# A change to a kernel

A Trainium2 kernel in raw Bass. Each change is traced through the code before it is run; then its result is given, and at the end why.

## The inputs

From the reference program:

~~~python
D_MODEL = 1024
BATCH = 1
SEQ = 1024
DEPTH = 1
CHUNK = 64
HEAD_DIM = 64
SB_HEADS = D_MODEL // 4 // HEAD_DIM
SB_WIDTH = SB_HEADS * HEAD_DIM
SB_BLOCK = 128
LRU_WIDTH = D_MODEL // 2
LRU_BLOCKS = 8
LRU_BLOCK_DIM = LRU_WIDTH // LRU_BLOCKS
LRU_C = 8.0
CONV_WIDTH = 4
SWA_HEADS = D_MODEL // 4 // HEAD_DIM
SWA_KV_HEADS = 2
SWA_GROUP = SWA_HEADS // SWA_KV_HEADS
SWA_WIDTH = SWA_HEADS * HEAD_DIM
SWA_KV_WIDTH = SWA_KV_HEADS * HEAD_DIM
WINDOW = 128
WINDOW_CHUNKS = WINDOW // CHUNK
REL_BUCKETS = 32
REL_MAX_DIST = 128
D_MIX = SB_WIDTH + LRU_WIDTH + SWA_WIDTH
D_IN = 3 * SB_WIDTH + 2 * LRU_WIDTH + SWA_WIDTH + 2 * SWA_KV_WIDTH
D_FF = 4 * D_MODEL
EPS = 1e-6
NEG_INF = -1e30
kernel_name = "hymba_style_sb_rglru_swa_encoder"
_drawn_inputs = setup_inputs
def setup_inputs(seed: int = 0) -> dict:
    key = jax.random.key(seed)
    ks = jax.random.split(key, 20)
    f32 = jnp.float32
    L = DEPTH
    def nrm(k, shape, scale):
        return jax.random.normal(k, shape, f32) * scale
    def gain(k, shape):
        return 1.0 + 0.05 * jax.random.normal(k, shape, f32)
    a0 = jax.random.uniform(ks[10], (L, LRU_WIDTH), f32, 0.9, 0.999)
    return {
        "x": jax.random.normal(ks[0], (BATCH, SEQ, D_MODEL), f32),
        "g_pre_mix": gain(ks[1], (L, D_MODEL)),
        "w_in": nrm(ks[2], (L, D_MODEL, D_IN), D_MODEL ** -0.5),
        "conv_w": nrm(ks[3], (L, CONV_WIDTH, LRU_WIDTH), CONV_WIDTH ** -0.5),
        "conv_b": nrm(ks[4], (L, LRU_WIDTH), 0.01),
        "lru_wa": nrm(ks[5], (L, LRU_BLOCKS, LRU_BLOCK_DIM, LRU_BLOCK_DIM), LRU_BLOCK_DIM ** -0.5),
        "lru_ba": nrm(ks[6], (L, LRU_WIDTH), 0.01),
        "lru_wx": nrm(ks[7], (L, LRU_BLOCKS, LRU_BLOCK_DIM, LRU_BLOCK_DIM), LRU_BLOCK_DIM ** -0.5),
        "lru_bx": nrm(ks[8], (L, LRU_WIDTH), 0.01),
        "lru_lambda": jnp.log(a0) - jnp.log1p(-a0),
        "swa_sinks": nrm(ks[9], (L, SWA_HEADS), 0.5),
        "rel_bias": nrm(ks[11], (REL_BUCKETS, SWA_HEADS), 0.5),
        "g_group": gain(ks[12], (L, D_MIX)),
        "w_out": nrm(ks[13], (L, D_MIX, D_MODEL), D_MIX ** -0.5),
        "g_post_mix": gain(ks[14], (L, D_MODEL)),
        "g_pre_mlp": gain(ks[15], (L, D_MODEL)),
        "w_ff_in": nrm(ks[16], (L, D_MODEL, D_FF), D_MODEL ** -0.5),
        "w_ff_out": nrm(ks[17], (L, D_FF, D_MODEL), D_FF ** -0.5),
        "g_post_mlp": gain(ks[18], (L, D_MODEL)),
    }
def setup_inputs(seed=0):
    import zlib
    import numpy as np
    out = dict(_drawn_inputs(seed))
    spreads = {}
    factors = {'lru_ba': 41.591, 'lru_bx': 29.392, 'swa_sinks': 200.0}
    for name, (base, spread) in spreads.items():
        noise = np.random.default_rng([zlib.crc32(name.encode()), seed]).standard_normal(out[name].shape)
        drawn = base * np.exp(spread * noise) if base else spread * noise
        out[name] = __import__('jax').numpy.asarray(drawn.astype(out[name].dtype))
    for name, factor in factors.items():
        out[name] = (out[name] * factor).astype(out[name].dtype)
    return out
~~~

## The kernel

This version passes the check below. Parts that the changes do not touch are left out, as marked.

~~~python
import math
from contextlib import ExitStack
import numpy as np
import concourse.bass as bass
from concourse import mybir
F32 = mybir.dt.float32
F32R = mybir.dt.float32r
U32 = mybir.dt.uint32
ALU = mybir.AluOpType
ACT = mybir.ActivationFunctionType
AX_X = mybir.AxisListType.X
P = 128
BANK = 512
S = 1024
D = 1024
# ... lines 16 to 27 left out
TOK = S // P
KD = D // P
HALVES = S // BANK
GRANULE = 256
IN_COLS = [768, 1024, 1280, 1536, 0, 256, 1792, 2048, 512]
N_IN = len(IN_COLS)
WARM_UP = 26
OUT_K = 4
N_OUT = 4
CHUNK_FF = 1024
STAGES = 2 * DFF // CHUNK_FF
PRODUCTS = 7
P1, P2, P6, P5, P7, P3, P4 = range(PRODUCTS)
FRESH = (P1, P2, P5, P4)
A_SLOTS, B_SLOTS = 3, 4
COLUMNS = {"g_pre_mix": KD, "g_pre_mlp": KD, "g_group": KD, "conv_w": CONV_WIDTH * LRU_TILES,
# ... lines 44 to 54 left out
def encoder_layer(nc, x, w_in, lru_wa, lru_wx, swa_sinks, rel_bias, w_out, g_post_mix, w_ff_in,
                  w_ff_out, g_post_mlp, onehot, x_turned, columns, out):
    h_dram = nc.dram_tensor("h_spill", [S, D], F32, kind="Internal").ap()
    rel_dram = nc.dram_tensor("rel_row", [4, REL_SPAN + 1], F32, kind="Internal").ap()
    with ExitStack() as ctx:
        K = 1024
        base = (nc.sbuf_base + 31) // 32 * 32
        ACT_AT, W_AT, STAGE_AT, Y_AT, X_AT, WORK_AT, CONST_AT = (
            base, base + 64 * K, base + 96 * K, base + 104 * K, base + 136 * K,
            base + 176 * K, base + 200 * K)
        cursor = [CONST_AT]
        def at(name, shape, offset, dt=F32):
            return nc.alloc_sbuf_tensor_at(name, shape, dt, offset=offset)
# ... lines 68 to 71 left out
        def sem(name):
            return ctx.enter_context(nc.semaphore(name))
        act_hi = at("act_hi", [P, KD, S], ACT_AT, F32R)
        act_lo = at("act_lo", [P, KD, S], ACT_AT + 32 * K, F32R)
        xt = at("xt", [P, KD, S], ACT_AT + 32 * K)
        vtok = at("vtok", [P, TOK, 256], ACT_AT)
        cvtok = at("cvtok", [P, TOK, P], ACT_AT + 8 * K)
        cvshift = at("cvshift", [P, TOK, P], ACT_AT + 12 * K)
        sb_w = at("sb_w", [P, 4, S], ACT_AT + 16 * K)
        sb_r = (at("sb_r0", [P, S], ACT_AT + 32 * K), at("sb_r1", [P, S], ACT_AT + 36 * K),
                at("sb_r2", [P, S], X_AT + 32 * K))
        sb_mask = at("sb_mask", [P, S], X_AT + 36 * K)
        win_sq = at("win_sq", [P, 2, S], ACT_AT + 40 * K)
        x_again = at("x_again", [P, 4, D], ACT_AT + 16 * K)
        y_early = at("y_early", [P, 4, D], ACT_AT + 48 * K)
        f11 = at("f11", [P, 4, BANK], WORK_AT)
        f12 = at("f12", [P, 4, BANK], WORK_AT + 8 * K)
        f21 = at("f21", [P, 4, BANK], WORK_AT + 16 * K)
        f22 = at("f22", [P, 4, BANK], ACT_AT + 24 * K)
        ut = (at("ut0", [P, KD, BANK], X_AT + 16 * K), at("ut1", [P, KD, BANK], ACT_AT + 48 * K))
        h_back = (at("h_back0", [P, 4, D], X_AT + 16 * K), at("h_back1", [P, 4, D], ACT_AT + 48 * K))
        a_sum = at("a_sum", [P, 4, BANK], W_AT)
        junk_late = at("junk_late", [P, D], W_AT)
        b_op = at("b_op", [P, B_SLOTS, 2, 2, BANK], W_AT + 8 * K, F32R)
        a_op = at("a_op", [P, A_SLOTS, 2, 2, BANK], ACT_AT, F32R)
# ... lines 97 to 103 stand in the diff
        stage = at("stage", [P, 2, 1024], STAGE_AT)
        y = at("y", [P, TOK, D], Y_AT)
# ... lines 106 to 112 stand in the diff
        ident = const("ident", P)
        ones = const("ones", 1)
        rs_row = const("rs_row", S)
        bias_band = const("bias_band", 4 * P)
        columns_c = const("columns_c", sum(COLUMNS.values()))
# ... lines 118 to 139 left out
        gate_w = work[:, 5, :].rearrange("p (m c f) -> p m c f", m=2, c=LRU_TILES)
        onehot_c = work[0:REL_BUCKETS, 0, 0:REL_SPAN + 1]
        rel_row = work[0:4, 1, 0:REL_SPAN + 1]
        flip = work[0:CHUNK, 3, 0:P]
        rel_slide = work[0:CHUNK, 2, 0:4 * P].rearrange("p (h k) -> p h k", h=4)
        ps = ctx.enter_context(nc.psum_tensor("ps", [P, 8, BANK], F32))
        wt_slots = (work[:, 4, :], work[:, 5, :], rs_row)
        win_p = (work[:, 1, :], work[:, 3, :], sb_w[:, 2, :], sb_w[:, 3, :])
# ... lines 148 to 153 left out
        w_hi_ready, w_lo_ready = sem("w_hi_ready"), sem("w_lo_ready")
# ... lines 155 to 185 left out
        row_copied, grp_rstd = sem("row_copied"), sem("grp_rstd")
        sq_summed = sem("sq_summed")
        grp_sq, grp_sum, grp_var, grp_rs0, mix_hi, mix_lo = (
            sem("grp_sq"), sem("grp_sum"), sem("grp_var"), sem("grp_rs0"),
# ... lines 190 to 197 stand in the diff
        a_hi_ready, a_lo_ready, b_hi_ready, b_lo_ready = (
            sem("a_hi_ready"), sem("a_lo_ready"), sem("b_hi_ready"), sem("b_lo_ready"))
        half_done, product_done = sem("half_done"), sem("product_done")
        act_evicted, dve_evicted = sem("act_evicted"), sem("dve_evicted")
# ... lines 202 to 220 left out
        ck_t, cv_t = xr[:, 8, :], xr[:, 9, :]
        o_t = [work[:, 0, :], work[:, 1, :], *[xr[:, 4 + c, :] for c in range(LRU_TILES)],
               work[:, 2, :], work[:, 3, :]]
        def w_slot(t, slot, kind):
# ... lines 225 to 231 stand in the diff
        def h_rows(i):
            return y[:, i, :] if i < 6 else gained_rows(i)
        DVE_TURNS = (5, 7, 9, 11)
        def turned_bank(t):
            return t if t < 4 else 4 + t % 4
        def turns_off(eng, t):
            by_dve = sum(u <= t for u in DVE_TURNS)
            eng.wait_ge(ut_by_act, t + 1 - by_dve)
            if by_dve:
                eng.wait_ge(ut_by_dve, by_dve)
        def turn_off(eng, t):
            by_dve = sum(u <= t for u in DVE_TURNS)
            if t in DVE_TURNS:
                eng.wait_ge(ut_by_dve, by_dve)
            else:
                eng.wait_ge(ut_by_act, t + 1 - by_dve)
        OUT_ORDER = ((0, 2), (1, 2), (0, 3), (1, 3)) + tuple((s, g) for s in range(2, TOK)
                                                             for g in (2, 3))
        def mixed(i):
            return added_to(2 * TOK + 2 * (OUT_ORDER.index((i, 3)) + 1))
# ... lines 252 to 261 left out
        def slot_free(eng, g):
            if 2 <= g < N_IN + 2:
                eng.wait_ge(proj_ready, 4 * (g - 1))
            elif g >= N_IN + 2:
                eng.wait_ge(y_ready, banks_out(g - 1 - N_IN))
# ... lines 267 to 293 left out
        N_PRODUCTS = PRODUCTS * STAGES
        def halves(s, i):
            return 2 * (PRODUCTS * s + i) + 2
# ... lines 297 to 302 left out
        def act_reads(n):
            count = 0
            for s, i in (divmod(m, PRODUCTS) for m in range(n)):
                if i in (P1, P6, P5, P7) and (s % 2 == 0 or s == 1):
                    count += 2
            return count
        def dve_reads(n):
            count = 0
            for s, i in (divmod(m, PRODUCTS) for m in range(n)):
                if i in (P2, P3, P4, P7):
                    count += 2
                if s % 2 and s > 1 and i in (P1, P6, P5, P7):
                    count += 2
            return count
        F_ORDER = ("f11", "f22", "f12", "f21")
        def f_count(s, name):
            return 4 * (s // 2) + F_ORDER.index(name) + 1
        IN_SUMS = ("T2", "S2", "T3", "S3", "S4", "T4", "T1")
        SUMS = (IN_SUMS, ("S1", *IN_SUMS))
        def sum_count(s, name):
            if name == "T1":
# ... lines 324 to 326 left out
            if s == 0 and name == "T2":
# ... lines 328 to 331 left out
        def _(sp):
            def half_granule(dst, src, piece, slot):
                if not (isinstance(piece, int) and piece < 2):
                    sp.wait_ge(w_lo_ready, piece - 1)
                sp.dma_start(dst, src).then_inc(stage_loaded[slot], 16)
# ... lines 337 to 386 left out
            for g in range(2, N_IN):
                load_in(g, w_in[0], IN_COLS[g])
            for n in range(2):
                load_out(N_IN + n, w_out[0], (2 * P, 4 * P), 512 * n)
            load_out(N_IN + 2, w_out[0], (0, 6 * P), 0)
            load_out(N_IN + 3, w_out[0], (0, 6 * P), 512)
# ... lines 393 to 397 left out
            sp.dma_start(rs_row[:, :], g_post_mix.partition_broadcast(P)).then_inc(rows_loaded, 16)
            sp.wait_ge(mix_lo, KD)
            sp.wait_ge(grp_sq, KD)
            for i in range(4):
                sp.dma_start(work[:, i, :], x[0, P * (i + 4):P * (i + 5), :])\
                    .then_inc(xb_loaded[1], 16)
            def block_of(s, i, j):
                at_chunk = CHUNK_FF * (s // 2)
                if s % 2:
                    rows, cols = at_chunk + BANK * i, BANK * j
                    w = w_ff_out[0]
                else:
                    rows, cols = BANK * i, at_chunk + BANK * j
                    w = w_ff_in[0]
                return w[rows:rows + BANK, cols:cols + BANK].rearrange("(k p) n -> p k n", p=P)
            sp.wait_ge(w_ready, HEADS)
# ... lines 414 to 422 stand in the diff
                sp.wait_ge(h_ready, i + 1)
                sp.dma_start(h_dram[P * i:P * (i + 1), :], y[:, i, :]).then_inc(h_stored[i], 16)
            sp.wait_ge(rows_loaded, 16)
            sp.dma_start(rs_row[:, :], g_post_mlp.partition_broadcast(P)).then_inc(rows_loaded, 16)
            for s in range(1, STAGES):
                sp.wait_ge(b_lo_ready, halves(s - 1, P7))
                sp.dma_start(wq12[:, :, :], block_of(s, 0, 1)).then_inc(wq_loaded[1], 16)
                sp.wait_ge(sums_ready, sum_count(s - 1, "T4"))
                sp.dma_start(wq11[:, :, :], block_of(s, 0, 0)).then_inc(wq_loaded[0], 16)
                sp.wait_ge(b_lo_ready, halves(s - 1, P3))
                sp.dma_start(wq22[:, :, :], block_of(s, 1, 1)).then_inc(wq_loaded[3], 16)
                sp.wait_ge(b_lo_ready, halves(s - 1, P4))
                sp.dma_start(wq21[:, :, :], block_of(s, 1, 0)).then_inc(wq_loaded[2], 16)
            for i in range(TOK):
                sp.wait_ge(h_stored[i], 16)
            sp.wait_ge(a_lo_ready, halves(STAGES - 2, P4))
# ... lines 439 to 446 left out
        def _(pool):
# ... lines 448 to 465 left out
            for c in range(LRU_TILES):
                g = xr[:, 4 + c, :]
                poly = work[:, 4, :]
# ... lines 469 to 471 left out
                after(nc.gpsimd.tensor_tensor(poly, g, g, ALU.mult))
                after(nc.gpsimd.tensor_scalar(poly, poly, 0.044715, 1.0, ALU.mult, ALU.add))
                nc.gpsimd.tensor_tensor(poly, poly, g, ALU.mult).then_inc(gelu_poly, 1)
# ... lines 475 to 483 left out
            sum_squares(0, [work[:, c, :] for c in range(LRU_TILES)])
# ... lines 485 to 495 left out
                    .then_inc(beta_masked, 1)
            for n in range(HEADS):
                if n == 2 * SUM_UNIT - 2:
                    sum_squares(1, [win_sq[:, 0, :], win_sq[:, 1, :]])
# ... lines 500 to 507 stand in the diff
                nc.gpsimd.tensor_tensor(gained_rows(i), y[:, i, :], rs_row[:, :],
                                        ALU.mult).then_inc(y_gain_done, 1)
        @block.tensor
        def _(pe):
# ... lines 512 to 518 left out
            def first_granule(half):
                whi, wlo = w_slot(w_hi, 0, "in"), w_slot(w_lo, 0, "in")
                toks = slice(BANK * half, BANK * (half + 1))
                for k in range(KD):
                    pe.wait_ge(u_lo_ready, KD * half + k + 1)
                    if half == 0 and k % 2 == 0:
                        pe.wait_ge(w_lo_ready if k % 4 else quarter_lo, k // 4 + 1)
                    for n in range(2):
                        cols = slice(P * n, P * (n + 1))
                        mm = three_passes(ps[:, proj_bank(0, n, half), :],
                                          (whi[:, k, cols], wlo[:, k, cols]),
                                          (act_hi[:, k, toks], act_lo[:, k, toks]),
                                          k == 0, k == KD - 1, True)
                        if k == KD - 1:
                            mm.then_inc(proj_ready, 1)
            def feature_major(g, n, half):
                whi, wlo = w_slot(w_hi, g % 2, "in"), w_slot(w_lo, g % 2, "in")
                for k in range(KD):
                    cols = slice(P * n, P * (n + 1))
                    toks = slice(BANK * half, BANK * (half + 1))
                    mm = three_passes(ps[:, proj_bank(g, n, half), :],
                                      (whi[:, k, cols], wlo[:, k, cols]),
                                      (act_hi[:, k, toks], act_lo[:, k, toks]),
                                      k == 0, k == KD - 1)
# ... lines 543 to 584 left out
            def window_scores(h):
# ... lines 586 to 591 left out
                elif h == 2:
                    pe.wait_ge(proj_copied, 4 * N_IN - 1)
                    pe.wait_ge(grp_var, 1)
                else:
                    pe.wait_ge(proj_copied, 4 * N_IN)
# ... lines 597 to 612 left out
            for g in range(1, N_IN):
                pe.wait_ge(w_lo_ready, 2 * (g + 1))
                for half in range(HALVES):
                    for n in range(2):
# ... lines 617 to 636 left out
                        if f == 4 * N_IN - 2:
                            pe.wait_ge(proj_copied, 4 * N_IN - 3)
# ... lines 639 to 729 left out
            def recurrent_out(n, ks=range(OUT_K)):
                g, s = divmod(n, TOK)
                if s == 0 and ks[0] == 0:
                    pe.wait_ge(w_lo_ready, 2 * (N_IN + g + 1))
# ... lines 734 to 783 left out
            def turn_hidden_inputs(ts):
                for t in ts:
                    half, k = divmod(t, KD)
# ... lines 787 to 789 left out
                    elif t < 8:
                        pe.wait_ge(y_added, added_to(Y0))
                    else:
                        turn_off(pe, t - 4)
# ... lines 794 to 798 left out
            for e, (s, g) in enumerate(OUT_ORDER):
# ... lines 800 to 802 left out
                if s == 0:
                    pe.wait_ge(w_lo_ready, 2 * (N_IN + g + 1))
                for i, k in enumerate((2, 0)):
                    pe.wait_ge(mix_lo, 6 + 2 * i)
                    if n + i >= N_EARLY + 4:
                        pe.wait_ge(y_added, added_to(n + i - 3))
                    token_major((N_IN + g) % 2, act_hi, act_lo, s, (k, k + 1), bank_out(n + i),
                                first=k, last=k + 1).then_inc(y_ready, 1)
                if e == 0:
                    group_sums(2, 0, work[:, 4, :])
# ... lines 813 to 826 left out
            def product(s, i):
                n = PRODUCTS * s + i
                last = n == N_PRODUCTS - 1
                for kk in range(2):
                    pe.wait_ge(a_lo_ready, 2 * n + kk + 1)
                    pe.wait_ge(b_lo_ready, 2 * n + kk + 1)
                    if kk == 0 and n >= 2:
                        if act_reads(n - 1):
# ... lines 835 to 848 stand in the diff
                    if kk == 0:
                        mm.then_inc(half_done, 1)
                if last:
                    for t in range(4):
# ... lines 853 to 856 left out
            for s in range(STAGES):
                for i in range(PRODUCTS):
                    if s == 0 and i == P2:
# ... lines 860 to 862 left out
        def _(act):
# ... lines 864 to 877 left out
            def squares(i, junk, rows=None):
                if n_squares[0]:
                    act.wait_ge(sumsq_ready, n_squares[0])
                n_squares[0] += 1
                nc.scalar.activation(junk, y[:, i, :] if rows is None else rows, ACT.Square,
                                     accum_out=sumsq[:, i:i + 1]).then_inc(sumsq_ready, 1)
            def first_rsqrt(cols, used):
# ... lines 885 to 888 left out
                after(nc.scalar.activation(ln_var[:, cols], sumsq[:, cols], ACT.Ln,
                                           scale=1.0 / D, bias=eps_c[:, :]))
                nc.scalar.activation(rs0[:, cols], ln_var[:, cols], ACT.Exp, scale=-0.5)\
                    .then_inc(rs0_ready, 1)
            def spread_copy():
                act.wait_ge(rs_spread, 1)
                for half in range(2):
                    ins = nc.scalar.copy(rs_row[:, BANK * half:BANK * (half + 1)],
# ... lines 897 to 1067 left out
            for n in range(HEADS):
# ... lines 1069 to 1083 left out
                if n == SPLIT_HEADS[0]:
                    split_hi(N_IN + 1, (N_IN + 1) % 2)
                if n == SPLIT_HEADS[1]:
                    split_hi(N_IN + 2, N_IN % 2)
# ... lines 1088 to 1092 left out
            for k in range(2):
                round_group(k, k)
            for n in range(2):
                nc.scalar.activation(work[:, 4 + n, :], o_t[n], ACT.Square).then_inc(grp_sq, 1)
            split_hi(N_IN + 3, (N_IN + 1) % 2)
            group_rsqrt(2)
            def mix_squares(i):
                act.wait_ge(y_added, mixed(i))
                squares(i, work[:, 5, :])
            def mix_root(j):
                tiles = MIX_SETS[j]
                first_rsqrt(slice(tiles[0], tiles[-1] + 1), 1)
            def scaled(i):
                if i < 6:
                    act.wait_ge(h_stored[i], 16)
                else:
                    act.wait_ge(h_ready, i + 1)
                nc.scalar.activation(h_rows(i), y[:, i, :], ACT.Copy, scale=norm_x[:, i:i + 1])\
                    .then_inc(hn_ready, 1)
            def turned(ts):
                for t in ts:
                    half, k = divmod(t, KD)
                    act.wait_ge(xt_ready, t + 1)
                    nc.scalar.activation(ut[half][:, k, :], ps[:, turned_bank(t), :], ACT.Copy,
                                         scale=g_pre_mlp_c[:, k:k + 1]).then_inc(ut_by_act, 1)
            def scaled_squares(i):
                squares(i, h_rows(i), h_rows(i))
            def a_source(s, i, kk):
                ks = slice(2 * kk, 2 * kk + 2)
                if s % 2:
                    if i in (P1, P2, P4):
                        name, t = {P1: ("f11", f11), P2: ("f12", f12), P4: ("f22", f22)}[i]
                        act.wait_ge(f_ready, f_count(s, name))
                    else:
                        name, t = {P6: ("S2", f11), P5: ("S1", f21), P7: ("S3", a_sum),
                                   P3: ("S4", f12)}[i]
                        act.wait_ge(sums_ready, sum_count(s, name))
                    return t[:, ks, :]
                if i in (P1, P2, P4):
                    first = 4 * (i != P1) + 2 * kk
                    half = int(i == P4)
                    if s == 0:
                        turns_off(act, KD * half + first + 1)
                    return ut[half][:, first:first + 2, :]
                if i == P5:
                    act.wait_ge(sums_ready, 3)
                    return ut[1][:, ks, :]
                name, t = {P6: ("S2", a_sum), P7: ("S3", f21), P3: ("S4", a_sum)}[i]
                act.wait_ge(sums_ready, sum_count(s, name))
                return t[:, ks, :]
            def b_source(s, i, kk):
                ks = slice(2 * kk, 2 * kk + 2)
                if i in (P1, P2, P3):
                    block, t = {P1: (0, wq11), P2: (2, wq21), P3: (3, wq22)}[i]
                    act.wait_ge(wq_loaded[block], 16 * (s + 1))
                else:
                    name, t = {P6: ("T2", wq11), P5: ("T1", w_sum), P7: ("T3", wq12),
                               P4: ("T4", wq21)}[i]
                    act.wait_ge(sums_ready, sum_count(s, name))
                return t[:, ks, :]
            def round_a(n, kk):
                half = 2 * n + kk
                src = a_source(*divmod(n, PRODUCTS), kk)
                if half >= A_SLOTS:
                    half_read(act, half - A_SLOTS)
                nc.scalar.copy(a_op[:, (half + 2) % A_SLOTS, 0], src).then_inc(a_hi_ready, 1)
            def round_b(n, kk):
                half = 2 * n + kk
                src = b_source(*divmod(n, PRODUCTS), kk)
                if half >= B_SLOTS:
                    half_read(act, half - B_SLOTS)
                nc.scalar.copy(b_op[:, (half + 3) % B_SLOTS, 0], src).then_inc(b_hi_ready, 1)
            def round_operands(n, kks=range(2)):
                for kk in kks:
                    round_a(n, kk)
                    round_b(n, kk)
            def evict(n):
                s, i = divmod(n, PRODUCTS)
                if i not in (P1, P6, P5, P7) or s % 2 and s > 1:
                    return
                if s == 1 and i == P1:
                    for t in range(6, TOK):
                        act.wait_ge(h_stored[t], 16)
                if s % 2 == 0 and i == P1 and s:
                    act.wait_ge(a_lo_ready, halves(s - 1, P4))
                    act.wait_ge(sums_ready, sum_count(s - 1, "T1"))
                if s % 2 == 0 and i == P7:
                    act.wait_ge(a_lo_ready, halves(s, P7))
                for pair in range(2):
                    act.wait_ge(product_done, 2 * n + pair + 1)
                    ts = slice(2 * pair, 2 * pair + 2)
                    if s % 2:
                        first = 2 * pair + (0 if i in (P1, P6) else 4)
                        c = 0 if i in (P1, P7) else 1
                        dst = y[:, first:first + 2, BANK * c:BANK * (c + 1)]
                    else:
                        dst = {P1: f11, P6: f12, P5: f22, P7: f21}[i][:, ts, :]
# ... lines 1190 to 1192 left out
            def relu_squared(s, i):
                f = {P2: f11, P7: f22, P3: f12, P4: f21}[i]
                act.wait_ge(dve_evicted, dve_reads(PRODUCTS * s + i + 1))
                n_relu[0] += 1
                nc.scalar.activation(f[:, :, :], f[:, :, :], ACT.Relu).then_inc(f_relu, 1)
                act.wait_ge(f_relu, n_relu[0])
                nc.scalar.activation(f[:, :, :], f[:, :, :], ACT.Square).then_inc(f_ready, 1)
            mix_squares(0)
            mix_squares(1)
            mix_root(0)
            mix_squares(2)
            scaled(0)
            scaled(1)
            mix_squares(3)
            mix_root(1)
            mix_squares(4)
            scaled(2)
            scaled(3)
            mix_squares(5)
            mix_root(2)
# ... lines 1213 to 1229 stand in the diff
            turned((12, 13, 14, 15))
            round_operands(1, [1])
            SQUARES_AT = {1: (6,), 2: (7,), 3: (0,), 4: (1,), 5: (2,), 6: (3,), 7: (4,), 8: (5,)}
            def late_squares(i, c, total):
# ... lines 1234 to 1238 left out
            last = PRODUCTS * (STAGES - 1)
            for n in range(N_PRODUCTS):
                s, i = divmod(n, PRODUCTS)
                if n:
                    evict(n - 1)
                    if n + 1 < N_PRODUCTS:
                        round_operands(n + 1)
                    for t in SQUARES_AT.get(n, ()):
                        scaled_squares(t)
                if s % 2 == 0 and i in (P6, P3, P4):
                    relu_squared(s, i - 1 if i != P6 else P2)
                if s % 2 and i == P1:
                    relu_squared(s - 1, P4)
                if n == last + P7:
                    act.wait_ge(a_lo_ready, halves(STAGES - 1, P7))
                    act.wait_ge(dve_evicted, dve_reads(last + P2 + 1))
                    for i in range(4):
                        late_squares(i, 0, sumsq_b)
                if n == last + P3:
                    act.wait_ge(dve_evicted, dve_reads(last + P7 + 1))
# ... lines 1259 to 1261 left out
            for i in range(TOK):
                act.wait_ge(dve_evicted, dve_reads(last + P3) + i // 2 + 1 if i < 4
                            else dve_reads(last + P3 + 1) + i - 3)
# ... lines 1265 to 1267 left out
                after(nc.scalar.activation(ln_var[:, i:i + 1], sumsq[:, i:i + 1], ACT.Ln,
                                           scale=1.0 / D, bias=var_b[:, i:i + 1]))
# ... lines 1270 to 1272 left out
        def _(dve):
# ... lines 1274 to 1278 left out
            def rest_weights(g, s, slot):
                dve.wait_ge(w_hi_ready, 2 * g + s + 1)
                cols = slice(1024 * s, 1024 * (s + 1))
                nc.vector.tensor_tensor(w_lo[:, slot, cols], stage[:, s, :],
                                        w_hi[:, slot, cols].bitcast(F32), ALU.subtract)\
                    .then_inc(w_lo_ready, 1)
# ... lines 1285 to 1310 left out
            def rest_inputs(part):
                half, k0, k1 = XT_PARTS[part]
                toks = slice(BANK * half, BANK * (half + 1))
                for k in range(k0, k1):
                    dve.wait_ge(u_hi_ready, KD * half + k + 1)
# ... lines 1316 to 1319 left out
            def rest_quarter(q):
# ... lines 1321 to 1323 left out
                nc.vector.tensor_tensor(w_lo[:, 0, cols], stage[:, s, BANK * odd:BANK * (odd + 1)],
                                        w_hi[:, 0, cols].bitcast(F32), ALU.subtract)\
                    .then_inc(w_lo_ready if odd else quarter_lo, 1)
# ... lines 1327 to 1342 left out
            nc.vector.tensor_scalar(decay_c[:, :], decay_c[:, :], LRU_C, None,
                                    ALU.mult).then_inc(lam_done, 1)
# ... lines 1345 to 1363 left out
            def recurrent_input(c):
# ... lines 1365 to 1370 left out
                nc.vector.scalar_tensor_tensor(out=dd, in0=e, scalar=1.0, in1=dd, op0=ALU.add,
                                               op1=ALU.mult).then_inc(one_minus, 1)
            def recurrent_scan(c):
# ... lines 1374 to 1377 left out
                nc.vector.tensor_tensor(gate, gate, poly, ALU.mult).then_inc(gelu_used, 1)
# ... lines 1379 to 1382 left out
                nc.vector.tensor_tensor(gate, gate, a, ALU.mult).then_inc(lru_done, 1)
            def copy_scaled(g, half, n):
                dve.wait_ge(proj_ready, 4 * g + 2 * half + n + 1)
                toks = slice(BANK * half, BANK * (half + 1))
                src = ps[:, proj_bank(g, n, half), :]
# ... lines 1388 to 1443 left out
            def window_norm(h):
# ... lines 1445 to 1449 left out
                nc.vector.tensor_tensor(s, s, d.unsqueeze(2).to_broadcast([P, TOK, P]),
                                        ALU.mult).then_inc(win_probs, 1)
            for g in range(N_IN):
# ... lines 1453 to 1474 left out
                if g < N_IN - 1:
# ... lines 1476 to 1479 left out
            def stick(n):
                left, w = sb_r[n % 3], sb_w[:, n % 4, :]
                dve.wait_ge(left_ready, n + 1)
                nc.vector.tensor_tensor_scan(backward(left, 1, keys(n) - 1),
                                             backward(left, 1, keys(n) - 1),
                                             backward(sb_mask, S - keys(n) + 1, keys(n) - 1),
                                             1.0, ALU.mult, ALU.max).then_inc(left_scanned, 1)
                dve.wait_ge(left_scanned, n + 1)
                dve.wait_ge(beta_masked, n + 1)
                nc.vector.tensor_tensor(w[:, 0:keys(n) - 1], w[:, 0:keys(n) - 1],
                                        left[:, 1:keys(n)], ALU.mult).then_inc(w_ready, 1)
# ... lines 1491 to 1499 left out
            def recurrent_row(n):
                g, s = divmod(n, TOK)
                dve.wait_ge(y_ready, n + 1)
                dst = (y_early if s < 4 else y)[:, s, BANK * g:BANK * (g + 1)]
                nc.vector.tensor_scalar(dst, ps[:, bank_out(n), :], rstd[:, s:s + 1], None,
                                        ALU.mult).then_inc(y_added, 1)
            dve.wait_ge(tables_ready, 2)
            for n in range(HEADS):
# ... lines 1508 to 1512 left out
                if n == SPLIT_HEADS[0] + 1:
                    split_lo(N_IN + 1, (N_IN + 1) % 2)
                if n == SPLIT_HEADS[1] + 2:
                    split_lo(N_IN + 2, N_IN % 2)
# ... lines 1517 to 1524 left out
            split_lo(N_IN + 3, (N_IN + 3) % 2)
            def mix_tiles(j):
                tiles = MIX_SETS[j]
                if j in (0, 2):
# ... lines 1529 to 1539 stand in the diff
                for grp in (1, 2):
                    n = 2 * TOK + 2 * e + grp - 1
                    dve.wait_ge(y_ready, n + 1)
                    if e == 0 and grp == 1:
                        dve.wait_ge(row_copied, N_EARLY)
                    if grp == 2 or s >= 4:
                        dve.wait_ge(y_added, added_to(n))
                    if e == 0 and grp == 2:
                        group_variance(2, 0)
                        group_rsqrt(2)
                    nc.vector.scalar_tensor_tensor(
                        out=y[:, s, cols], in0=ps[:, bank_out(n), :],
                        scalar=rstd[:, TOK * grp + s:TOK * grp + s + 1],
                        in1=(y_early if grp == 1 and s < 4 else y)[:, s, cols],
                        op0=ALU.mult, op1=ALU.add).then_inc(y_added, 1)
            def turned(ts):
                for t in ts:
                    half, k = divmod(t, KD)
                    dve.wait_ge(xt_ready, t + 1)
                    nc.vector.tensor_scalar(ut[half][:, k, :], ps[:, turned_bank(t), :],
                                            g_pre_mlp_c[:, k:k + 1], None, ALU.mult)\
                        .then_inc(ut_by_dve, 1)
            def a_source(s, i, kk):
                ks = slice(2 * kk, 2 * kk + 2)
                if s % 2:
                    return {P1: f11, P2: f12, P6: f11, P5: f21, P7: a_sum, P3: f12,
                            P4: f22}[i][:, ks, :]
                if i in (P1, P2, P4):
                    first = 4 * (i != P1) + 2 * kk
                    return ut[int(i == P4)][:, first:first + 2, :]
                return {P6: a_sum, P5: ut[1], P7: f21, P3: a_sum}[i][:, ks, :]
            def rest_a(n, kk):
                half = 2 * n + kk
                slot = a_op[:, (half + 2) % A_SLOTS]
                dve.wait_ge(a_hi_ready, half + 1)
                nc.vector.tensor_tensor(slot[:, 1], a_source(*divmod(n, PRODUCTS), kk),
                                        slot[:, 0].bitcast(F32), ALU.subtract)\
                    .then_inc(a_lo_ready, 1)
            def rest_b(n, kk):
                half = 2 * n + kk
                slot = b_op[:, (half + 3) % B_SLOTS]
                src = {P1: wq11, P2: wq21, P6: wq11, P5: w_sum, P7: wq12, P3: wq22,
                       P4: wq21}[n % PRODUCTS][:, 2 * kk:2 * kk + 2, :]
                dve.wait_ge(b_hi_ready, half + 1)
                nc.vector.tensor_tensor(slot[:, 1], src, slot[:, 0].bitcast(F32),
                                        ALU.subtract).then_inc(b_lo_ready, 1)
            def rest_operands(n, kks=range(2)):
                if n == N_PRODUCTS:
                    return
                for kk in kks:
                    rest_a(n, kk)
                    rest_b(n, kk)
            def block_sum(s, name):
                u11, u12, u21, u22 = ut[0][:, 0:4], ut[0][:, 4:8], ut[1][:, 0:4], ut[1][:, 4:8]
                if name[0] == "T":
                    out, a, b = {"T1": (w_sum, wq12, wq11), "T2": (wq11, wq22, w_sum),
                                 "T3": (wq12, wq22, wq12), "T4": (wq21, wq21, wq11)}[name]
                    for block in {"T1": (0, 1), "T2": (3,), "T3": (), "T4": ()}[name]:
                        dve.wait_ge(wq_loaded[block], 16 * (s + 1))
                    if name != "T1":
                        dve.wait_ge(sums_ready, sum_count(s, "T2" if name == "T4" else "T1"))
                elif s % 2:
                    out, a, b = {"S1": (f21, f21, f22), "S2": (f11, f21, f11),
                                 "S3": (a_sum, f22, f11), "S4": (f12, f12, f11)}[name]
                    if name == "S1":
                        dve.wait_ge(f_ready, f_count(s, "f21"))
                    else:
                        dve.wait_ge(sums_ready, sum_count(s, "S1" if name == "S2" else "S2"))
                else:
                    out, a, b = {"S1": (u21, u21, u22), "S2": (a_sum, u21, u11),
                                 "S3": (f21, u22, a_sum), "S4": (a_sum, u12, a_sum)}[name]
                    if name == "S1":
                        turns_off(dve, 2 * KD - 1)
                    else:
                        dve.wait_ge(sums_ready, 3 if name == "S2" else sum_count(s, "S2"))
                nc.vector.tensor_tensor(out[:, :, :], a[:, :, :], b[:, :, :],
                                        ALU.add if name == "S1" else ALU.subtract)\
                    .then_inc(sums_ready, 1)
            n_evicted = [0]
            def added(dst, bank):
                n_evicted[0] += 1
                nc.vector.tensor_tensor(dst, dst, ps[:, bank:bank + 2, :], ALU.add)\
                    .then_inc(dve_evicted, 1)
            def evict_hidden(n, s, i):
                if i not in (P2, P7, P3, P4):
                    return
                f = {P2: f11, P7: f22, P3: f12, P4: f21}[i]
                copied = {P2: P1, P7: P5, P3: P6, P4: P7}[i]
                dve.wait_ge(act_evicted, act_reads(PRODUCTS * s + copied + 1))
                for pair in range(2):
                    dve.wait_ge(product_done, 2 * n + pair + 1)
                    if i == P7:
                        dve.wait_ge(act_evicted, act_reads(n) + pair + 1)
                    added(f[:, 2 * pair:2 * pair + 2, :], 4 * (n % 2) + 2 * pair)
            def evict_output(n, s, i):
                blocks = {P1: ((0, 0),), P2: ((0, 0),), P6: ((0, 1),), P5: ((1, 1),),
                          P7: ((1, 1), (1, 0)), P3: ((0, 1),), P4: ((1, 0),)}[i]
                if s == 1:
                    if i in (P1, P6, P5):
                        return
                    if i == P7:
                        blocks = blocks[:1]
                    copied = {P2: P1, P7: P5, P3: P6, P4: P7}[i]
                    dve.wait_ge(act_evicted, act_reads(PRODUCTS * s + copied + 1))
                dve.wait_ge(dve_evicted, n_evicted[0])
                for pair in range(2):
                    dve.wait_ge(product_done, 2 * n + pair + 1)
                    if s == 1 and i == P7:
# ... lines 1648 to 1652 left out
            def evict(n):
                s, i = divmod(n, PRODUCTS)
# ... lines 1655 to 1658 left out
            def gained_half(i, c):
                cols = slice(BANK * c, BANK * (c + 1))
                nc.vector.tensor_tensor(out_gained[i // 4][:, i % 4, cols], y[:, i, cols], rs_row[:, cols],
                                        ALU.mult).then_inc(out_gain_done, 1)
            SUMS_AT = (("S1", "T2", "S2"), ("T3",), ("S3",), ("S4",), ("T4",), (), ("T1",))
            mix_rows(0)
# ... lines 1665 to 1682 stand in the diff
            block_sum(0, "S1")
            for n in range(N_PRODUCTS):
                s, i = divmod(n, PRODUCTS)
                if n:
                    if i != P2:
                        rest_operands(n + 1, [0])
                    evict(n - 1)
                    rest_operands(n + 1, range(2) if i == P2 else [1])
                for name in SUMS_AT[i]:
                    if name == "T1":
                        if s + 1 < STAGES:
                            block_sum(s + 1, name)
                    elif s % 2 or name != "S1" and (s or name != "T2"):
                        block_sum(s, name)
                if n == 2 * PRODUCTS - 1:
                    e = var[:, 0:TOK]
                    dve.wait_ge(sumsq_ready, 3 * TOK)
                    after(nc.vector.scalar_tensor_tensor(out=e, in0=norm_x, scalar=EPS, in1=norm_x,
                                                         op0=ALU.mult, op1=ALU.mult))
                    after(nc.vector.scalar_tensor_tensor(out=e, in0=sumsq[:, :], scalar=1.0 / D,
                                                         in1=e, op0=ALU.mult, op1=ALU.add))
                    nc.vector.scalar_tensor_tensor(out=eps_row, in0=e, scalar=EPS, in1=e,
                                                   op0=ALU.mult, op1=ALU.mult)\
                        .then_inc(eps_row_ready, 1)
                if n == N_PRODUCTS - 2:
                    dve.wait_ge(rows_loaded, 32)
                    dve.wait_ge(b_lo_ready, halves(STAGES - 1, P4))
                    for i in range(4):
                        gained_half(i, 0)
            def final_tile(i):
                nc.vector.scalar_tensor_tensor(out=y[:, i, :], in0=out_gained[i // 4][:, i % 4, :],
                                               scalar=rstd[:, i:i + 1],
                                               in1=h_back[i // 4][:, i % 4, :],
                                               op0=ALU.mult, op1=ALU.add).then_inc(out_ready, 1)
            def final_rsqrt(tiles, count):
                cols = slice(tiles[0], tiles[-1] + 1)
                dve.wait_ge(sumsq_ready, 4 * TOK + tiles[-1] + 1)
                after(nc.vector.scalar_tensor_tensor(out=var[:, cols], in0=sumsq[:, cols],
                                                     scalar=1.0 / D, in1=var_b[:, cols],
                                                     op0=ALU.mult, op1=ALU.add))
# ... lines 1723 to 1781 left out
~~~

## The check

Each version is built for the chip and then run in the instruction-level simulator with its race detector on. The run must end, and the outputs must be finite and agree with the reference within bounds. A version can fail by a data race, a semaphore race, a deadlock, NaN or inf, wrong values, a read of memory that it has not written, or a refusal by the build. The simulator fills memory that was never written with NaN and refuses most reads of bytes that still belong to an earlier tile.

## Change 1, to the kernel above

~~~diff
--- before.py
+++ after.py
@@ -97,7 +97,7 @@
         wq21 = at("wq21", [P, 4, BANK], X_AT)
         wq12 = at("wq12", [P, 4, BANK], X_AT + 8 * K)
         wq22 = at("wq22", [P, 4, BANK], ACT_AT + 32 * K)
-        w_sum = at("w_sum", [P, 4, BANK], ACT_AT + 40 * K)
+        w_sum = at("w_sum", [P, 4, BANK], STAGE_AT)
         wq11 = at("wq11", [P, 4, BANK], X_AT + 32 * K)
         w_hi = at("w_hi", [P, 2, 2048], W_AT, F32R)
         w_lo = at("w_lo", [P, 2, 2048], W_AT + 16 * K, F32R)
@@ -106,7 +106,7 @@
         xr = at("xr", [P, 10, S], X_AT)
         f_hi = at("f_hi", [P, OUT_K, S], X_AT, F32R)
         f_lo = at("f_lo", [P, OUT_K, S], X_AT + 16 * K, F32R)
-        y_gained = (at("y_gained0", [P, 2, D], STAGE_AT), at("y_gained1", [P, 2, D], X_AT + 8 * K),
+        y_gained = (at("y_gained0", [P, 2, D], X_AT + 16 * K), at("y_gained1", [P, 2, D], X_AT + 24 * K),
                     at("y_gained2", [P, 2, D], ACT_AT + 24 * K))
         out_gained = (at("out_gained0", [P, 4, D], X_AT), at("out_gained1", [P, 4, D], ACT_AT + 32 * K))
         work = at("work", [P, 6, S], WORK_AT)
@@ -190,8 +190,8 @@
             sem("mix_hi"), sem("mix_lo"))
         y_ready, y_added = sem("y_ready"), sem("y_added")
         xb_loaded = [sem(f"xb_loaded{i}") for i in range(2)]
-        rows_loaded, y_gain_done, h_ready, h_stored = (
-            sem("rows_loaded"), sem("y_gain_done"), sem("h_ready"),
+        rows_loaded, y_gain_done, last_gained, h_ready, h_stored = (
+            sem("rows_loaded"), sem("y_gain_done"), sem("last_gained"), sem("h_ready"),
             [sem(f"h_stored{i}") for i in range(TOK)])
         hn_ready, ut_by_act, ut_by_dve = sem("hn_ready"), sem("ut_by_act"), sem("ut_by_dve")
         wq_loaded = [sem(f"wq_loaded{i}") for i in range(4)]
@@ -225,7 +225,7 @@
             v = t[:, slot, :]
             return (v.rearrange("p (k n) -> p k n", k=KD) if kind == "in"
                     else v.rearrange("p (k n) -> p k n", k=OUT_K))
-        MIX_SETS = ((0, 1), (2, 3), (4, 5), (6,), (7,))
+        MIX_SETS = ((0, 1), (2, 3), (4, 5), (6, 7))
         N_ROOTS = 1 + len(MIX_SETS)
         def gained_rows(i):
             return y_gained[(0, 1, 0, 2)[i // 2]][:, i % 2, :]
@@ -414,9 +414,8 @@
             sp.dma_start(wq11[:, :, :], block_of(0, 0, 0)).then_inc(wq_loaded[0], 16)
             sp.wait_ge(y_ready, 2 * TOK)
             sp.dma_start(wq21[:, :, :], block_of(0, 1, 0)).then_inc(wq_loaded[2], 16)
+            sp.dma_start(wq12[:, :, :], block_of(0, 0, 1)).then_inc(wq_loaded[1], 16)
             for i in range(TOK):
-                if i == 4:
-                    sp.dma_start(wq12[:, :, :], block_of(0, 0, 1)).then_inc(wq_loaded[1], 16)
                 if i == 6:
                     sp.wait_ge(y_ready, Y0)
                     sp.dma_start(wq22[:, :, :], block_of(0, 1, 1)).then_inc(wq_loaded[3], 16)
@@ -500,8 +499,7 @@
                 keep_before(n)
             sum_squares(2, [work[:, 4, :], work[:, 5, :]])
             pool.wait_ge(rows_loaded, 16)
-            pool.wait_ge(w_lo_ready, 2 * (N_IN + N_OUT))
-            for i in range(TOK):
+            for i in range(TOK - 1):
                 pool.wait_ge(y_added, mixed(i))
                 if i >= 4:
                     pool.wait_ge(h_ready, min(i - 3, 2) if i < 6 else 4)
@@ -835,14 +833,16 @@
                             pe.wait_ge(act_evicted, act_reads(n - 1))
                         if dve_reads(n - 1):
                             pe.wait_ge(dve_evicted, dve_reads(n - 1))
-                    elif kk == 0:
-                        turns_off(pe, 2 * KD - 1 if n else 3)
+                    elif n == 0 and kk == 0:
+                        turns_off(pe, 3)
                     if last:
                         continue
                     for k in range(2):
                         for t in range(4):
                             if n == 0:
                                 turn_hidden_inputs(TURNS_AT[kk].get(4 * k + t, ()))
+                            elif n == 1 and kk == 0 and k == 0:
+                                turn_off(pe, 2 * KD - 4 + t)
                             mm = half_product(s, n, kk, k, t, i in FRESH)
                             if kk == 1 and k == 1 and t % 2:
                                 mm.then_inc(product_done, 1)
@@ -1213,17 +1213,16 @@
             act.wait_ge(h_ready, 6)
             round_b(0, 0)
             mix_squares(6)
-            mix_root(3)
             turned((0, 1))
             round_a(0, 0)
+            mix_squares(7)
+            mix_root(3)
             turned((2, 3))
-            mix_squares(7)
-            mix_root(4)
+            round_operands(0, [1])
             scaled(4)
             scaled(5)
-            round_operands(0, [1])
+            turned((4,))
             scaled(6)
-            turned((4,))
             scaled(7)
             turned((6, 8, 10))
             round_operands(1, [0])
@@ -1529,11 +1528,19 @@
                     dve.wait_ge(xb_loaded[j // 2], 64)
                 rsqrt(slice(tiles[0], tiles[-1] + 1), 2 + j)
                 for i in tiles:
-                    dve.wait_ge(y_gain_done, i + 1)
+                    if i < TOK - 1:
+                        dve.wait_ge(y_gain_done, i + 1)
+                    else:
+                        dve.wait_ge(last_gained, 1)
                     nc.vector.scalar_tensor_tensor(
                         out=y[:, i, :], in0=gained_rows(i), scalar=rstd[:, i:i + 1],
                         in1=x_again[:, i, :] if i < 4 else work[:, i - 4, :],
                         op0=ALU.mult, op1=ALU.add).then_inc(h_ready, 1)
+            def gained_last():
+                i = TOK - 1
+                dve.wait_ge(y_added, mixed(i))
+                nc.vector.tensor_tensor(gained_rows(i), y[:, i, :], rs_row[:, :], ALU.mult)\
+                    .then_inc(last_gained, 1)
             def mix_rows(e):
                 s, g = OUT_ORDER[e]
                 cols = slice(BANK * (g % 2), BANK * (g % 2 + 1))
@@ -1665,18 +1672,18 @@
             for j in range(3):
                 for e in range(4 * j + 1, 4 * j + 5):
                     mix_rows(e)
+                    if e == 6:
+                        block_sum(0, "T1")
                 mix_tiles(j)
             mix_rows(13)
             rest_b(0, 0)
             mix_rows(14)
             mix_rows(15)
             rest_a(0, 0)
+            gained_last()
             mix_tiles(3)
-            mix_tiles(4)
             rest_operands(0, [1])
-            turned((5, 7))
-            block_sum(0, "T1")
-            turned((9, 11))
+            turned((5, 7, 9, 11))
             rest_operands(1, [0])
             block_sum(0, "T2")
             rest_operands(1, [1])
~~~

### Trace

1. The hunks in order.
 - `w_sum` moves from `ACT_AT + 40 * K` to `STAGE_AT`, 8 KiB.
 - `y_gained0` and `y_gained1` move to `X_AT + 16 * K` and `X_AT + 24 * K`.
 - A semaphore `last_gained` is added.
 - `MIX_SETS` merges tiles 6 and 7.
 - The SP load of `wq12` no longer waits for the h loop.
 - Pool drops its `w_lo_ready` wait and stops at tile 6.
 - PE's n=1 wait becomes one `turn_off` per bank.
 - ACT reorders roots, rounding and scaling.
 - DVE gains `gained_last`, waits on `last_gained` for tile 7, and runs `block_sum(0, "T1")` after e=6.

2. Extents relative to `base`: W_AT 64K, STAGE_AT 96K, Y_AT 104K, X_AT 136K. New `w_sum` is [P,4,512] fp32, so 96K to 104K. Its neighbours there are `stage` and `b_op`, the latter `[P, B_SLOTS, 2, 2, BANK]` at `W_AT + 8 * K`. One slot is 2·2·512·4 = 8 KiB; four slots make 32 KiB, from 72K to 104K. Slot 3 is therefore exactly 96K to 104K, the same bytes as `w_sum`: the hi half lies over `w_sum[:, 0:2]`, the lo half over `w_sum[:, 2:4]`.

3. Is `stage` itself finished before T1? DVE issues `split_lo(N_IN + 3, ...)` before the mix loop; `rest_weights` waits for `w_hi_ready`, so the ACT reads are done, and DVE's own `y_added` wait in `mix_rows(0)` covers its reads of `stage`. T1 waits for `wq_loaded[0]` and `[1]`. This part closes.

4. Does slot 3 come into use while T1 is live? Both rounding routines index `(half + 3) % B_SLOTS`, so half 0 uses slot 3. In DVE, T1 is issued at e=6, inside j=1. ACT runs `act.wait_ge(h_ready, 6)` and then `round_b(0, 0)`. `h_ready` reaches 6 only in `mix_tiles(2)`, after T1. So ACT's copy overwrites `w_sum[:, 0:2]` with rounded `wq11`, and `rest_b(0, 0)` overwrites the other half with the residue. Later `block_sum(0, "T2")` computes `wq22 - w_sum` from those bytes. T2 is wrong on every schedule, as are P6 and T4, which takes T2. These accesses are ordered (h_ready, then b_hi_ready), so this is finite wrong data, not a race.

5. Are later pairings ordered too? Slot 3 holds halves 0, 4, 8, 12, 16.
 - Half 4 (n=2): ACT waits for T2 through `b_source` P6, so T2's read is ordered.
 - ACT's `round_b(3, 1)` reads `w_sum[:, 2:4]`, the lo half written by `rest_b(2, 0)`. ACT's preceding `round_a(3, 1)` is half 7 and calls `half_read(act, 4)`; PE consumed half 4 only after its `b_lo_ready`. Ordered.
 - Half 8 (n=4): ACT's `round_a(4, 0)` waits for S3, which DVE issues after `rest_b(3, 1)`. Ordered.

6. Half 12 and T1 of stage 1. `SUMS_AT[6]` makes DVE run `block_sum(1, "T1")` in trip n=6, writing 96K to 104K. Before it come `rest_operands(7, [0])`, `evict(5)` and `rest_operands(7, [1])`. The last waits for `a_hi_ready` 16, which ACT gives after `half_read(act, 12)`, so PE's read of half 12 is past (the body of `half_read` is left out).

7. Half 16 is `round_b(8, 0)`, slot (16+3)%4 = 3, issued by ACT in trip n=7. Is that write ordered against T1(1)? The last waits ahead of it are:
 - In trip 6, `relu_squared(0, P3)` waits for `dve_reads(6)`, that is DVE's `evict(5)`, which precedes T1(1).
 - `evict(6)` returns, since P4 is not in its list.
 - `round_a(8, 0)` reads `f12`, released by ACT's own `f_ready`, and calls `half_read(act, 13)`.
 - `round_b(8, 0)` waits for `half_read(act, 12)` and `wq_loaded[2]` at 32. SP issues that load after `b_lo_ready` 14, reached in DVE's trip 5.

 None implies T1(1) has run. In the other direction, T1(1) waits only for wq11 and wq12 loads, after `a_hi_ready` and `b_hi_ready` at 16. ACT's increment for half 16 is number 17. So two engines write the same 4 KiB with nothing ordering them: a write-write race. At the old address the two buffers were disjoint.

8. `y_gained` in X: Pool writes after `mixed(i)`, beyond all recurrent rows, so `f_lo` is consumed. ACT's `turned((0, 1))` writes ut0 there after `h_ready` 6, which covers the last readers, tiles 4 and 5. Closes. `wq12` lands on `f_hi` bytes after `y_ready` 2·TOK, and `y_gained1` is gone from them. Closes.

9. Tile 7: `gained_last` waits for `mixed(7)`, i.e. e=15, already issued on DVE. `y_gained2` overlies `x_again` rows 2 and 3, read by DVE earlier. `last_gained` 1 is waited for in `mix_tiles(3)`. ACT's `mix_squares(7)` needs only e=15, so `rest_a(0, 0)`, waiting for ACT's half 0, forms no cycle with it.

10. `round_operands(0, [1])` writes a slot 0, over `act_hi` k=0 and 1, and b slot 0, over `w_hi`. It now follows `mix_squares(7)`, whose wait covers every output matmul. Closes.

11. PE at n=1 writes banks 4 to 7; `turned_bank(12..15)` is 4 to 7, and `turn_off` waits for each by ACT. Matches.

12. Weighing: moving `w_sum` onto `b_op` slot 3 breaks at least two things. The T1 contents are lost in stage 0 on every schedule, which would show as wrong values at the end. The unordered ACT and DVE writes of step 7 exist on every schedule as well, and a race detector meets them while the run is under way, before outputs are compared. The forecast is a data race, with wrong values as the alternative.

Verdict before the run: it fails with a data race (chance of passing: 3 in 100).

### Result

The version read memory that it had not written, or went out of bounds.

~~~text
RuntimeError: Attempt to read data for sbuf tensor w_sum_78 (id: 35) accessed memory that's potentially conflicting with
  - b_op_73 (line 67, 
~~~

## Trying a fix

Step 4 found it: `w_sum_78` (id 35) is refused because `b_op_73` slot 3 owns its bytes; line 67 is the shared allocator, and the message is cut there. `w_sum` needs its disjoint old address, and T1 must then follow `mix_rows(15)`, because `act_lo` k=2,3 lies there.

~~~diff
--- before.py
+++ after.py
@@ -98,5 +98,5 @@
         wq12 = at("wq12", [P, 4, BANK], X_AT + 8 * K)
         wq22 = at("wq22", [P, 4, BANK], ACT_AT + 32 * K)
-        w_sum = at("w_sum", [P, 4, BANK], STAGE_AT)
+        w_sum = at("w_sum", [P, 4, BANK], ACT_AT + 40 * K)
         wq11 = at("wq11", [P, 4, BANK], X_AT + 32 * K)
         w_hi = at("w_hi", [P, 2, 2048], W_AT, F32R)
@@ -1673,6 +1673,4 @@
                 for e in range(4 * j + 1, 4 * j + 5):
                     mix_rows(e)
-                    if e == 6:
-                        block_sum(0, "T1")
                 mix_tiles(j)
             mix_rows(13)
@@ -1684,4 +1682,5 @@
             mix_tiles(3)
             rest_operands(0, [1])
+            block_sum(0, "T1")
             turned((5, 7, 9, 11))
             rest_operands(1, [0])
~~~

T1 follows the last `y_ready` wait, so PE has finished with `act_lo`, and no half of `b_op` reaches `w_sum`, which also removes the race of step 7. T1, T2 and S1 keep their order, so the counts hold. The moved `y_gained` tiles, the merged root and the per-bank waits were never proved by the run, because it stopped earlier; left-out lines could hide a fault there. A pass is more likely. Chance of passing: 77 in 100.

The patched version passed the check.

The pass confirms that the build and simulator accept the disjoint `w_sum` and the later T1; no chip ran it. It cures the fault. It gives up two parts of the change, the move of `w_sum` and T1's overlap with output work after e=6, and keeps the rest. The pass covers the other hunks together and proves none of them alone. The forecast's reason "because it stopped earlier" does not fit all of them: if T2 was the refused read, DVE had already issued all of `mix_tiles`, which uses the moved `y_gained` tiles and the merged root. That run did not reach the comparison of the outputs. No other place to mend shows in the printed code.

## Why change 1 failed

The check's stated rule decides this: most reads of bytes that belong to another tile are refused, however well the accesses are ordered. Before the change, `w_sum` at `ACT_AT + 40 * K` shared no byte with `b_op`. The `stage` bytes were already those of slot 3, but their earlier users were done before ACT's `round_b(0, 0)`, which waits for `h_ready` 6. T2 is likely the refused read, since it is the first one printed.

A chip would be harmed: T2 would subtract rounded weights and residues instead of T1.

The trace in hindsight. Step 4 reached the cause, but went wrong in concluding "this is finite wrong data"; that these accesses are ordered and are no race was right. It assumed that an ordered read of another tensor's bytes runs through to the output comparison. The check states that most such reads are refused, and this one was, so the run ends there, likely at T2.

Step 12 repeated the mistake: it weighed only a race and wrong values, and put the race first. By its own steps the race belongs to n=6 and n=7, while T2 is issued before the `for n in range(N_PRODUCTS)` loop.

Step 5 tested only order. Half 4, at n=2, overwrites `w_sum` again before P5 at n=3 reads it. The step named the residue that `round_b(3, 1)` reads there, but did not say that P5 therefore gets wrong bytes in place of T1, or that this read too would be refused.

Step 7's unordered write pair follows from the printed waits, with the body of `half_read` left out, but the failing run did not show it.

To carry over. When a buffer is moved onto another's bytes, list each slot of the ring there against the moved buffer's write-to-last-read span. In this check, an ordered overwrite through another name followed by a read through the old one is in most cases a refused read, met before any comparison of values.
